# A change to a kernel

A Trainium2 kernel in raw Bass. Each change is traced through the code before it is run; then its result is given, and at the end why.

## The inputs

From the reference program:

~~~python
D_MODEL = 1024
BATCH = 1
SEQ = 512
DEPTH = 1
GRID_W = 64
CTX_LEN = 256
N_ADA = 6
DIFF_HEADS = 8
DIFF_DH = 64
Q_W = 2 * DIFF_HEADS * DIFF_DH
K_W = 2 * DIFF_HEADS * DIFF_DH
V_W = DIFF_HEADS * 2 * DIFF_DH
ATTN_OUT = V_W
Q_BLK = 128
ROPE_BASE = 10000.0
SGU_CHUNK = 128
SGU_GROUPS = 8
SGU_W = 1024
SGU_GROUP_W = SGU_W // SGU_GROUPS
Z_W = 2 * SGU_W
GATE_W = 2 * D_MODEL
IN_W = Q_W + K_W + V_W + Z_W + GATE_W
PEER_HEADS = 8
PEER_N_KEYS = 128
PEER_N_EXPERTS = PEER_N_KEYS * PEER_N_KEYS
PEER_TOPK = 16
PEER_PK_DIM = 128
PEER_Q_DIM = 2 * PEER_PK_DIM
PEER_BLK = 128
RMS_EPS = 1e-6
DEPTH_2 = 2
N_MIXERS = 2
RWKV_HEAD = 64
RWKV_HEADS = D_MODEL // RWKV_HEAD
DECAY_LORA = 64
AAA_LORA = 64
MV_LORA = 32
GATE_LORA = 160
GN_EPS = 64e-5
N_RWKV_BRANCHES = 6
ATT_HEADS = 16
QK_HEAD = 64
V_HEAD = 64
Q_LORA = 256
KV_LORA = 128
IDX_HEADS = 8
IDX_DIM = 64
TOPK_MAX = 256
Q_BLOCK = 128
DSA_IN = Q_LORA + KV_LORA + IDX_DIM + IDX_HEADS
REL_BUCKETS = 32
REL_MAX_DIST = 128
def setup_inputs(seed=0):
    out = dict(first_inputs(seed))
    for name, value in second_inputs(seed + 1).items():
        if name != "x":
            out[name + "_2"] = value
    return out
def setup_inputs(seed=0):
    import zlib
    import numpy as np
    out = dict(_drawn_inputs(seed))
    spreads = {}
    factors = {'g_pre_mix': 4.968,
     'g_post_mix': 6.045,
     'g_post_ffn': 8.0,
     'b_gate': 8.0,
     'lambda_q1': 4.087,
     'lambda_q2': 8.0,
     'lambda_k2': 3.921,
     'subln_g': 7.364,
     'sgu_ln_g': 7.849,
     'sgu_ln_b': 7.892,
     'sgu_b': 7.763,
     'rwkv_w1_2': 5.348,
     'rwkv_w2_2': 5.242,
     'rwkv_a0_2': 5.475,
     'rwkv_k_k_2': 8.0,
     'rwkv_k_a_2': 5.014,
     'rwkv_lnx_g_2': 8.0,
     'rwkv_lnx_b_2': 8.0,
     'dsa_q_norm_g_2': 8.0,
     'dsa_kv_norm_g_2': 8.0,
     'dsa_kidx_g_2': 8.0,
     'dsa_kidx_b_2': 8.0,
     'ffn_conv_b_2': 5.959}
    for name, (base, spread) in spreads.items():
        noise = np.random.default_rng([zlib.crc32(name.encode()), seed]).standard_normal(out[name].shape)
        drawn = base * np.exp(spread * noise) if base else spread * noise
        out[name] = __import__('jax').numpy.asarray(drawn.astype(out[name].dtype))
    for name, factor in factors.items():
        out[name] = (out[name] * factor).astype(out[name].dtype)
    return out
~~~

## The kernel

This version passes the check below. Parts that the changes do not touch are left out, as marked.

~~~python
from contextlib import ExitStack, contextmanager
import numpy as np
import concourse.bass as bass
from concourse import mybir
F32 = mybir.dt.float32
F32R = mybir.dt.float32r
U32 = mybir.dt.uint32
ALU = mybir.AluOpType
ACT = mybir.ActivationFunctionType
AX = mybir.AxisListType
P = 128
D = 1024
T = 512
CTX = 256
KD = D // P
TT = T // P
W = 512
HEADS = 16
DH = 64
LK = T + CTX
# ... lines 21 to 30 left out
def phase(nc, *names, also=()):
    with ExitStack() as ctx:
        sems = [ctx.enter_context(nc.semaphore(n, num=SEM_BASE + i)) for i, n in enumerate(names)]
        yield sems
        first = min([SEM_BASE, *(sem.num for sem in also)])
        nc.all_engine_barrier(sems_to_clear=range(first, SEM_BASE + len(names)))
def gather_semaphores(nc, ctx, table, slots):
    first = GATHER_BASE[table]
    return [ctx.enter_context(nc.semaphore(f"{table}{n}_rows_loaded", num=first + n)) for n in range(slots)]
class Steps:
    def __init__(self, eng, sem):
        self.eng, self.sem, self.n = eng, sem, 0
    def __call__(self, ins, wait=True):
        ins.then_inc(self.sem, 1)
# ... lines 45 to 49 left out
def tensors(nc, ctx):
    def sb(name, shape, dt=F32):
        return ctx.enter_context(nc.sbuf_tensor(name, shape, dt, allow_name_mangling=True))
    def ps(name, shape, dt=F32):
        return ctx.enter_context(nc.psum_tensor(name, shape, dt, allow_name_mangling=True))
    return sb, ps
def root_reciprocal(pool, steps, out, src, eps, mhalf):
    steps(pool.tensor_scalar(out, src, eps, None, ALU.add))
    return pool.tensor_tensor(out, out, mhalf, ALU.pow)
def over_partitions(row):
    return row.to_broadcast([P, row.shape[1]])
def product3(pe, out, left, right, start, stop):
    pe.matmul(out, left[0], right[0], start=start, stop=False)
    pe.matmul(out, left[0], right[1], start=False, stop=False)
    return pe.matmul(out, left[1], right[0], start=False, stop=stop)
def split_pair(nc, ctx, name, tokens=T):
    sb, _ = tensors(nc, ctx)
    return tuple(sb(f"{name}_{part}", [P, KD, tokens], F32R) for part in ("hi", "lo"))
def split_lo(dve, split, i, acc, hi_done, copied):
    cols = slice(i * P, (i + 1) * P)
    dve.wait_ge(hi_done, i + 1)
    dve.tensor_tensor(split[1][:, :, cols], acc[:, i % 2], split[0][:, :, cols].bitcast(F32), ALU.subtract).then_inc(copied, 1)
def diff_attention(nc, d, split, kept, kept_loaded):
    VH = 8
# ... lines 74 to 87 stand in the diff
        hold = sb("at_hold", [P, (TT + KT) * D + P])
        v = sb("at_v", [P, KT, D])
        qT = sb("at_qT", [P, KD, T])
        kT = sb("at_kT", [P, KD, LK])
        lam4 = sb("at_lam4", [P, 4, DH])
        lam = sb("at_lam", [P, 8])
        gs = sb("at_gs", [P, P])
        tmp = sb("at_tmp", [P, 2, DH])
        e = sb("at_e", [P, 2, 2, LK])
        a = sb("at_a", [P, 2, LK])
# ... lines 98 to 146 stand in the diff
                            rows = slice(DH * c, DH * c + DH)
                            lhs = qT[rows, h, i * P:(i + 1) * P]
                            pe.matmul(sc[:, c, 0:W], lhs, kT[rows, h, 0:W], start=True, stop=True)
                            pe.matmul(sc[:, c, W:LK], lhs, kT[rows, h, W:LK], start=True,
                                      stop=True).then_inc(scores_done, 1)
                    if 2 <= n <= N + 1:
                        m = n - 2
                        pe.wait_ge(probs_done, m + 1)
# ... lines 155 to 197 stand in the diff
                        for c in range(2):
# ... lines 199 to 229 stand in the diff
                step.wait()
                dve.sem_inc(lam_summed, 1)
# ... lines 232 to 238 stand in the diff
                    step(dve.scalar_tensor_tensor(rs[:, 1, m:m + 1], rs[:, 1, m:m + 1], lam[:, 5:6], st[:, m, 2:3],
                                                  ALU.mult, ALU.mult))
                    if m >= 2:
                        dve.wait_ge(probs_turned, m - 1)
# ... lines 243 to 278 stand in the diff
    U, V, GA, GS, Y = 3 * D, 4 * D, 5 * D, 6 * D, 0
    first_col = [V, V + W, U, U + W, D, D + W, 2 * D, 2 * D + W, 0, W, GA, GA + W, GS, GS + W, Y, Y + W]
    KV, Q = (4, 5, 6, 7), (8, 9)
    tiles = [6 if b in KV else 4 for b in range(NB)]
    before = [sum(tiles[:b]) for b in range(NB + 1)]
    bank_at = [before[b] + (2 + G if b > 4 else 0) + (2 * TT if b > Q[-1] else 0) for b in range(NB)]
    SUM = bank_at[4] + tiles[4]
    MIX, TURN = SUM + 2, bank_at[Q[-1]] + tiles[Q[-1]]
    copied_before = [sum(tiles[4:b]) for b in range(NB + 1)]
    stores = [b for b in range(NB) if b in KV + Q + (10, 11, 14, 15)]
    stored_before = {b: sum(tiles[c] for c in stores if c < b) for b in stores}
    with phase(nc, "r0_loaded", "r1_loaded", "r2_loaded", "r3_loaded", "r4_loaded", "r5_loaded", "r6_loaded", "r7_loaded",
               "s0_stored", "s1_stored", "s2_stored", "s3_stored", "s4_stored", "s5_stored", "s6_stored", "s7_stored",
               "small_loaded", "w_hi", "w_lo", "slice_used", "unit_done", "gelu_done", "averaged", "rooted", "v_done", "mixed",
               "gated", "turned", "hi_done", "lo_done", "copied", "ga_done", "gs_done", "rotated", "c_loaded", "silu_done",
               "x0_loaded", "x1_loaded", "x2_loaded", "x3_loaded", "x4_loaded", "x5_loaded",
               "a0_loaded", "a1_loaded", "a2_loaded", "a3_loaded", "a0_begun", "a1_begun", "a2_begun", "a3_begun", "squared", "row_rooted", "row_scaled", "row_turned", "row_out",
               "mod_summed", "mod_out", "mod_turned", "mod_added", "h_hi", "h_full", "h_lo",
               "m0_loaded", "m1_loaded", "m2_loaded", "m3_loaded", "added_up", "late_summed", "late_row", "late_stored",
               "pool_steps", "dve_steps") as (
            r0_loaded, r1_loaded, r2_loaded, r3_loaded, r4_loaded, r5_loaded, r6_loaded, r7_loaded,
            s0_stored, s1_stored, s2_stored, s3_stored, s4_stored, s5_stored, s6_stored, s7_stored,
            small_loaded, w_hi, w_lo, slice_used, unit_done, gelu_done, averaged, rooted, v_done, mixed,
            gated, turned, hi_done, lo_done, copied, ga_done, gs_done, rotated, c_loaded, silu_done,
            x0_loaded, x1_loaded, x2_loaded, x3_loaded, x4_loaded, x5_loaded,
            a0_loaded, a1_loaded, a2_loaded, a3_loaded, a0_begun, a1_begun, a2_begun, a3_begun, squared, row_rooted, row_scaled, row_turned, row_out,
            mod_summed, mod_out, mod_turned, mod_added, h_hi, h_full, h_lo,
            m0_loaded, m1_loaded, m2_loaded, m3_loaded, added_up, late_summed, late_row, late_stored,
            pool_steps, dve_steps), ExitStack() as ctx:
        sb, ps = tensors(nc, ctx)
        with ExitStack() as own:
            early, _ = tensors(nc, own)
            ada = [early("ip_ada", [P, 2, KD, W])]
        with ExitStack() as own:
# ... lines 313 to 316 left out
        with ExitStack() as own:
            early, _ = tensors(nc, own)
            rows = early("ip_rows", [P, XT, D])
            xT = early("ip_xT", [P, KD, LK])
        h = split_pair(nc, ctx, "ip_h", LK)
        with ExitStack() as own:
# ... lines 323 to 334 left out
        st = sb("ip_st", [P, TT, 2, 6])
        mv = sb("ip_mv", [P, TT, 2])
        rs = sb("ip_rs", [P, TT])
        mhalf = sb("ip_mhalf", [P, 1])
        ident = sb("ip_ident", [P, P])
        rope = sb("ip_rope", [P, 2, TT, DH])
# ... lines 341 to 348 left out
        ss = sb("ip_ss", [P, XT])
# ... lines 350 to 353 left out
        acc = ps("ip_acc", [P, 8, W])
        junk = stage[:, 0:2].rearrange("p a w -> p (a w)")
        gs = z[:, :, D:2 * D]
# ... lines 357 to 383 left out
        def used(eng, n):
            b, k = divmod(n, KD)
# ... lines 386 to 389 left out
        def cols(b):
            return slice(first_col[b] % D, first_col[b] % D + W)
        def row_turn(i):
            return acc[:, i % 2 * 2:i % 2 * 2 + 2, :].rearrange("p b w -> p (b w)").rearrange("p (k t) -> p k t", k=KD)
        def side(u):
            return slice(CTX, LK) if u == 0 else slice(0, CTX)
        turned_tiles = [(b, t) for b in (4, 5) for t in range(2, 6)] + [(b, t) for b in Q for t in range(TT)]
        with nc.Block() as block:
            @block.sync
            def _(sp):
                def load(n):
                    b, k = divmod(n, KD)
# ... lines 402 to 405 left out
                def store(b):
                    for t in range(tiles[b]):
                        n = stored_before[b] + t
                        rows = slice(t * P, (t + 1) * P)
# ... lines 410 to 420 left out
                def load_piece(j):
                    k, q = divmod(j, 4)
# ... lines 423 to 429 left out
                sp.dma_start(ident[:], d["ident"]).then_inc(c_loaded, 16)
                sp.dma_start(bcol[:], d["b_cols"]).then_inc(c_loaded, 16)
                sp.dma_start(gcol[:], d["g_cols"]).then_inc(c_loaded, 16)
                for n in range(AB):
                    for u in range(2):
                        half = slice(u * KD // 2, (u + 1) * KD // 2)
# ... lines 436 to 439 left out
                for b in range(NB + 2):
                    for k in range(KD):
# ... lines 442 to 448 left out
                        if n == NB * KD - 1:
# ... lines 450 to 452 left out
                            sp.dma_start(kept[2][:], d["ident"]).then_inc(kept_loaded[0], 16)
# ... lines 454 to 466 left out
            def _(pe):
                def product(b):
                    xh, xl = s if b >= 14 else h
                    start = 0 if b in KV or b >= 14 else CTX
                    for k in range(KD):
# ... lines 472 to 477 left out
                        for t in range(tiles[b]):
                            if k == 0:
                                free(pe, bank_at[b] + t)
                            tok = slice(start + t * P, start + (t + 1) * P)
# ... lines 482 to 503 left out
                def turn_rows(n):
                    pe.wait_ge(row_scaled, n + 1)
                    if n >= 2:
                        pe.wait_ge(row_out, n - 1)
                    for k in range(KD):
                        mm = pe.transpose(row_turn(n)[:, k, :], rows[:, row_order[n], k * P:(k + 1) * P], ident[:])
                    mm.then_inc(row_turned, 1)
# ... lines 511 to 519 left out
                for b in range(NB):
# ... lines 521 to 531 left out
                    if b == 4:
                        pe.wait_ge(small_loaded, 112)
# ... lines 534 to 538 left out
                    if b == Q[-1]:
                        pe.wait_ge(gated, G)
                        for i in range(TT):
# ... lines 542 to 545 left out
                            mm.then_inc(turned, 1)
            @block.scalar
            def _(act):
# ... lines 549 to 553 left out
                def scale_rows(n):
                    i = row_order[n]
                    act.wait_ge(row_rooted, n + 1)
                    act.activation(rows[:, i], rows[:, i], ACT.Copy, scale=rstd[:, i:i + 1]).then_inc(row_scaled, 1)
                def split_h(u, k):
                    act.activation(h[0][:, k, side(u)], xT[:, k, side(u)], ACT.Identity, bias=vec[:, k, u:u + 1],
                                   scale=gain[:, k, u:u + 1]).then_inc(h_hi, 1)
                act.wait_ge(c_loaded, 64)
                act.activation(cs[:], cc[:], ACT.Silu).then_inc(silu_done, 1)
                for n, i in enumerate(row_order):
                    act.wait_ge(x_loaded[i], 16)
                    if n:
                        act.wait_ge(squared, n)
                    act.activation(junk, rows[:, i], ACT.Square, scale=D ** -0.5, accum_out=ss[:, i:i + 1]).then_inc(squared, 1)
# ... lines 568 to 578 left out
                act.dma_start(ws[:], d["sgu_wT"]).then_inc(small_loaded, 16)
                act.dma_start(bs[:], d["sgu_bT"]).then_inc(small_loaded, 16)
                act.dma_start(gv[:], over_partitions(d["sgu_ln_g"])).then_inc(small_loaded, 16)
                act.dma_start(bv[:], over_partitions(d["sgu_ln_b"])).then_inc(small_loaded, 16)
                act.dma_start(bg[:], over_partitions(d["b_gate"])).then_inc(small_loaded, 16)
                act.dma_start(rope[:], d["rope"]).then_inc(small_loaded, 16)
                act.dma_start(late[:], d["b_late"]).then_inc(small_loaded, 16)
# ... lines 586 to 588 left out
                for b in range(NB):
# ... lines 590 to 597 left out
                    if b == Q[-1]:
                        act.wait_ge(late_stored, 16)
                        for i in range(TT):
                            act.wait_ge(turned, i + 1)
# ... lines 602 to 607 left out
                    if b in (12, 13):
                        for t in range(TT):
                            act.wait_ge(copied, copied_before[b] + t + 1)
                            act.activation(gs[:, t, cols(b)], gs[:, t, cols(b)], ACT.Sigmoid).then_inc(gs_done, 1)
            @block.gpsimd
            def _(pool):
                steps = Steps(pool, pool_steps)
                steps(pool.memset(mhalf[:], -0.5))
                steps(pool.memset(xhalf[:], -0.5))
                for n, i in enumerate(row_order):
                    pool.wait_ge(squared, n + 1)
                    root_reciprocal(pool, steps, rstd[:, i:i + 1], ss[:, i:i + 1], 1e-6, xhalf[:, i:i + 1]).then_inc(row_rooted, 1)
                for n in range(NB * KD):
                    pool.wait_ge(w_hi, n + 1)
                    pool.tensor_tensor(wl[:, n % RING], raw[:, n % RING], wh[:, n % RING].bitcast(F32),
                                       ALU.subtract).then_inc(w_lo, 1)
                    if n == 5 * KD - 1:
                        for i in range(TT):
                            pool.wait_ge(averaged, i + 1)
                            root_reciprocal(pool, steps, rs[:, i:i + 1], mv[:, i, 1:2], 1e-5, mhalf[:]).then_inc(rooted, 1)
            @block.vector
            def _(dve):
# ... lines 630 to 669 left out
                def lower_h(u, k):
# ... lines 671 to 674 left out
                    dve.tensor_tensor(h[1][:, k, side(u)], at, h[0][:, k, side(u)].bitcast(F32), ALU.subtract).then_inc(h_lo, 1)
# ... lines 676 to 701 left out
                dve.wait_ge(small_loaded, 112)
                for i in range(TT):
                    v = z[:, i, D:2 * D]
                    dve.wait_ge(gelu_done, TT + i + 1)
                    for half in range(2):
                        step(dve.bn_stats(st[:, i, half, :], v[:, half * W:(half + 1) * W]), wait=False)
                    step.wait()
                    dve.bn_aggr(mv[:, i, :], st[:, i].rearrange("p s c -> p (s c)")).then_inc(averaged, 1)
                for i in range(TT):
# ... lines 711 to 714 left out
                    dve.scalar_tensor_tensor(v, v, rs[:, i:i + 1], bv[:], ALU.mult, ALU.add).then_inc(v_done, 1)
# ... lines 716 to 728 left out
                for i in range(TT):
                    at = slice(i * P, (i + 1) * P)
                    dve.wait_ge(hi_done, i + 1)
                    dve.tensor_tensor(s[1][:, :, at], turn(i), s[0][:, :, at].bitcast(F32), ALU.subtract).then_inc(lo_done, 1)
# ... lines 733 to 738 left out
                for b in (14, 15):
                    for t in range(TT):
                        dve.wait_ge(unit_done, before[b] + t + 1)
                        dve.wait_ge(gs_done, (b - 14) * TT + t + 1)
                        dve.tensor_tensor(place(b, t), bank(bank_at[b] + t), gs[:, t, cols(b)], ALU.mult).then_inc(copied, 1)
def mix_and_query(nc, d, x, keys_in, keys_loaded):
    CR, QB = 16, 4
    with phase(nc, "a0_loaded", "a1_loaded", "a2_loaded", "a3_loaded", "o0_loaded", "o1_loaded", "c0_loaded", "c1_loaded", "c2_loaded",
# ... lines 747 to 755 left out
        sb, ps = tensors(nc, ctx)
        xh, xl = x
        xr = sb("mq_x", [P, D])
        rows = sb("mq_rows", [P, 2, D])
# ... lines 760 to 763 left out
        st = sb("mq_st", [P, TT, 4])
        mhalf = sb("mq_mhalf", [P, 1])
        ident = sb("mq_ident", [P, P])
# ... lines 767 to 808 left out
        with nc.Block() as block:
            @block.sync
            def _(sp):
# ... lines 812 to 881 left out
                for n in range(7, QB * TT):
                    store_q(n)
                    if n == 10:
                        sp.wait_ge(o_done, TT)
# ... lines 886 to 894 left out
            def _(pe):
# ... lines 896 to 910 left out
                def turn_rows(n, j):
                    pe.wait_ge(rows_ready, j + 1)
                    for k in range(KD):
                        mm = pe.transpose(turn(n)[:, k, :], rows[:, j % 2, k * P:(k + 1) * P], ident[:])
                    mm.then_inc(turned, 1)
# ... lines 916 to 978 left out
            def _(act):
# ... lines 980 to 982 left out
                def o_split(k):
                    act.wait_ge(o_loaded[k % 2], 16 * (k // 2 + 1))
                    act.activation(oh[:, k], raw[:, k % 2], ACT.Copy).then_inc(o_hi, 1)
# ... lines 986 to 996 left out
                def copy_hi(n, i, j):
                    act.wait_ge(turned, j + 1)
                    act.activation(xh[:, :, tok(i)], turn(n), ACT.Copy).then_inc(hi_done, 1)
                def square_y(i):
                    act.wait_ge(o_done, i + 1)
                    if i:
                        act.wait_ge(summed, 2 * i)
                    act.activation(halves(junk[:]), pair(O[i]), ACT.Square, scale=D ** -0.5,
                                   accum_out=st[:, i, 0:1]).then_inc(summed, 1)
                def square_x(i):
                    act.wait_ge(x_done, i + 1)
                    act.wait_ge(summed, 2 * i + 1)
                    act.activation(junk[:], xs[i][:], ACT.Square, scale=D ** -0.5, accum_out=st[:, i, 2:3]).then_inc(summed, 1)
# ... lines 1010 to 1064 left out
            def _(pool):
                steps = Steps(pool, pool_steps)
# ... lines 1067 to 1073 left out
                def root(i, at):
# ... lines 1075 to 1100 left out
            def _(dve):
                step = Steps(dve, dve_steps)
                def combine(i):
                    c = rows[:, i % 2]
                    dve.wait_ge(a_done, i + 1)
                    dve.wait_ge(gates_loaded, 32 * (i + 1))
                    if i >= 2:
                        dve.wait_ge(turned, i - 1)
                    step(dve.tensor_tensor(halves(c), pair(A[i]), halves(gates[:, 0]), ALU.mult))
                    dve.tensor_tensor(c, c, gates[:, 1], ALU.add).then_inc(rows_ready, 1)
                    dve.wait_ge(rows_ready, i + 1)
                    dve.sem_inc(combined, 1)
# ... lines 1113 to 1152 left out
PH = 8
TK = 16
NK = 128
HK = PH * TK
SEG = 2 * PH
# ... lines 1158 to 1171 left out
    sb, _ = tensors(nc, ctx)
# ... lines 1173 to 1179 left out
def expert_scores(nc, d, x, ut, ut_loaded, total, picked, weight, n_loaded, keyed, first):
# ... lines 1181 to 1192 left out
    with phase(nc, "u0_loaded", "u1_loaded", "u2_loaded", "u3_loaded", "u_hi", "u_lo", "h_done", "gelu_done",
# ... lines 1194 to 1205 left out
        sb, ps = tensors(nc, ctx)
        xh, xl = x
        hb = ps("ex_hb", [P, 2, T])
        with ExitStack() as own:
            sb, ps = tensors(nc, own)
            q = sb("ec_q", [P, 2, SEG, NK])
            junk = sb("ec_junk", [P, 2, NK])
            ss = sb("ec_ss", [P, TT, SEG])
            mhalf = sb("ec_mhalf", [P, SEG])
            keys = sb("ec_keys", [P, 2, NK])
            qT = sb("ec_qT", [P, SEG, P])
# ... lines 1217 to 1226 left out
            part = sb("ec_part", [P, 4, PH, TK], U32)
# ... lines 1228 to 1231 left out
            sc = ps("ec_sc", [P, SEG, NK])
        with ExitStack() as own:
            sb, ps = tensors(nc, own)
# ... lines 1235 to 1238 left out
        sb, ps = tensors(nc, ctx)
# ... lines 1240 to 1245 left out
        ident = sb("ec_ident", [P, P])
# ... lines 1247 to 1257 left out
        with nc.Block() as block:
# ... lines 1259 to 1264 left out
                def step(at, n):
                    sp.wait_ge(u_lo, at + 1)
                    load_u(at + SLOTS, n % SLOTS)
                    store(at - LATE, n - LATE)
# ... lines 1269 to 1364 left out
            def _(act):
# ... lines 1366 to 1375 left out
                def square(i):
                    act.wait_ge(loaded[i], 16)
                    for g in range(SEG):
                        if i * SEG + g >= 2:
                            act.wait_ge(squared, i * SEG + g - 1)
                        act.activation(junk[:, g % 2, :], q[:, i % 2, g, :], ACT.Square, scale=NK ** -0.5,
                                       accum_out=ss[:, i, g:g + 1]).then_inc(squared, 1)
# ... lines 1383 to 1476 left out
            def _(pool):
                steps = Steps(pool, pool_steps)
# ... lines 1479 to 1484 left out
                def root(i):
# ... lines 1486 to 1511 left out
            def _(dve):
# ... lines 1513 to 1558 left out
                def heads(rows):
# ... lines 1560 to 1647 left out
def expert_sums(nc, d, total, picked, weight, n_loaded, keyed, ready, next_in, next_loaded, rows_stored):
# ... lines 1649 to 1652 left out
    with phase(nc, "e0_loaded", "e1_loaded", "v0_loaded", "v1_loaded", "v_hi", "v_lo", "gated", "act_hi", "act_lo", "key_done",
# ... lines 1654 to 1658 left out
        sb, ps = tensors(nc, ctx)
# ... lines 1660 to 1669 left out
        ident = sb("jn_ident", [P, P])
        junk = sb("jn_junk", [P, 2, D])
        st = sb("jn_st", [P, TT, 2])
        mhalf = sb("jn_mhalf", [P, 1])
# ... lines 1674 to 1686 left out
        with nc.Block() as block:
# ... lines 1688 to 1754 left out
            def _(act):
# ... lines 1756 to 1768 left out
                def square(i):
                    if i:
                        act.wait_ge(out_done, i)
                    else:
                        act.wait_ge(summed, NK + 1)
                    if i >= 2:
                        act.wait_ge(squared, i - 1)
                    act.activation(junk[:, i % 2], y_row(i), ACT.Square, scale=D ** -0.5, accum_out=st[:, i, 0:1]).then_inc(squared, 1)
# ... lines 1777 to 1789 left out
            def _(pool):
                steps = Steps(pool, pool_steps)
# ... lines 1792 to 1842 left out
        sb, _ = tensors(nc, own)
# ... lines 1844 to 1854 left out
def projected_ffn(nc, d, x, w, n, x_in, x_out, first, onward=None, onward_loaded=None, bias_stored=None):
# ... lines 1856 to 1865 left out
    with phase(nc, "p0_loaded", "p1_loaded", "p2_loaded", "p3_loaded", "p_hi", "p_lo", "rows_loaded", "vec_loaded", "tile_done",
# ... lines 1867 to 1876 left out
        sb, ps = tensors(nc, ctx)
# ... lines 1878 to 1881 left out
        ident = sb("pf_ident", [P, P])
        st = sb("pf_st", [P, 2, TT, 2, 6])
        mv = sb("pf_mv", [P, 2, TT, 2])
        rs = sb("pf_rs", [P, 2, TT])
        mhalf = sb("pf_mhalf", [P, 2])
# ... lines 1887 to 1917 left out
        order = [b for half in (1, 0) for b in range(half * 4, half * 4 + 4)]
# ... lines 1919 to 1935 left out
        with nc.Block() as block:
# ... lines 1937 to 1985 left out
            def _(pe):
# ... lines 1987 to 1992 left out
                def turn_rows(i, ready, done):
                    pe.wait_ge(ready, i + 1)
                    for k in range(KD):
                        mm = pe.transpose(turn(i)[:, k, :], xr[:, i, k * P:(k + 1) * P], ident[:])
                    mm.then_inc(done, 1)
# ... lines 1998 to 2088 left out
            def _(act):
                def split(count, u):
                    act.wait_ge(w_loaded[u], count * 32)
                    act.activation(wh[:, u], raw[:, u], ACT.Copy).then_inc(w_hi, 1)
                def copy_hi(i):
                    act.wait_ge(turned, i + 1)
                    act.activation(xh[:, :, tok(i)], turn(i), ACT.Copy).then_inc(hi_done, 1)
# ... lines 2096 to 2106 left out
                with act.Fori(0, C // 2) as i:
                    for u in range(2):
                        act.wait_ge(h_done, i * 2 + u + 1)
                        for s in range(2):
                            act.wait_ge(up_done, i * 4 + 2 * u + s + 1)
                            ch = bass.ds(i * 2 + (u + s * C), 1)
                            act.activation(cv[:, u, s, :], up[:, u, s, :], ACT.Identity, bias=cb[:, ch],
                                           scale=cw[:, ch, 2]).then_inc(base_done, 1)
# ... lines 2115 to 2150 left out
            def _(pool):
                steps = Steps(pool, pool_steps)
                def split(b, u):
                    pool.wait_ge(w_hi, b + 1)
                    pool.tensor_tensor(wl[:, u], raw[:, u], wh[:, u].bitcast(F32), ALU.subtract).then_inc(w_lo, 1)
                def root(j, i, ready, done):
# ... lines 2157 to 2260 left out
RC = 64
NC_ = T // RC
LOG_DECAY = -float(np.exp(-0.5))
def rwkv_inputs(nc, d, given, low_loaded, rows_stored, carried, gates, stored, slot_loaded, masks_loaded):
# ... lines 2265 to 2267 left out
    with phase(nc, "small_loaded", "w0_loaded", "w1_loaded", "mixed", "low_done", "low_ready",
# ... lines 2269 to 2272 left out
        sb, ps = tensors(nc, ctx)
# ... lines 2274 to 2295 left out
        with nc.Block() as block:
# ... lines 2297 to 2382 left out
            def _(act):
# ... lines 2384 to 2393 left out
                with act.Fori(0, KD // 2) as i:
                    for u in range(2):
# ... lines 2396 to 2399 left out
                        for j, what in enumerate(ORDER):
                            act.wait_ge(bank_done, i * 12 + (6 * u + j + 1))
                            if what in (3, 4):
                                out = a5[:, u, what]
                                ins = act.activation(out, acc[:, j, :], ACT.Sigmoid, bias=w0[:, what - 3, q])
# ... lines 2405 to 2453 left out
                        def step(ins, wait=True):
                            nonlocal steps
                            ins.then_inc(dve_steps, 1)
                            steps += 1
                            if wait:
                                dve.wait_ge(dve_steps, base + steps)
# ... lines 2460 to 2523 left out
        sb, ps = tensors(nc, ctx)
        bonus, gate, norm = gates
        _, ar01, bk01, vT01, mask2, lmask, emask, eye, ident, _, _ = carried
# ... lines 2527 to 2562 left out
        heads = [slice(RC * c, RC * c + RC) for c in range(2)]
# ... lines 2564 to 2568 left out
        split = [(c, e, c ^ turn) for turn in range(2) for e in range(NC_) for c in range(2)]
# ... lines 2570 to 2908 left out
        sb, ps = tensors(nc, ctx)
# ... lines 2910 to 2921 left out
        heads = [slice(RC * c, RC * c + RC) for c in range(2)]
# ... lines 2923 to 3066 left out
        sb, _ = tensors(nc, ctx)
# ... lines 3068 to 3071 left out
AH = 16
# ... lines 3073 to 3082 left out
        sb, ps = tensors(nc, ctx)
# ... lines 3084 to 3119 left out
    N = AH * TT
# ... lines 3121 to 3125 left out
    def job(n):
        return n % AH, n // AH
# ... lines 3128 to 3135 left out
        sb, ps = tensors(nc, ctx)
        r = sb("ck_r", [P, 2, T])
        sc = sb("ck_sc", [P, TT, T])
        top = sb("ck_top", [P, 2, 8])
        tb = sb("sa_tb", [P, AH, T])
        ident = sb("sa_ident", [P, P])
# ... lines 3142 to 3145 left out
        st = sb("sa_st", [P, N, 2])
        rs = sb("sa_rs", [P, N])
        rows = sb("sa_rows", [P, TT, D])
# ... lines 3149 to 3311 left out
        sb, _ = tensors(nc, ctx)
        o = {"qT": sb("so_qT", [P, KD, T]), "kT": sb("so_kT", [P, KD, T]), "v": sb("so_v", [P, TT, D]),
             "qiT": sb("so_qiT", [P, IH // 2, T]), "kiT": sb("so_kiT", [P, T]), "wi": sb("so_wi", [P, TT, IH]),
             "am": sb("so_am", [P, TT, T])}
# ... lines 3316 to 3337 left out
        sb, _ = tensors(nc, ctx)
# ... lines 3339 to 3349 left out
        sb, _ = tensors(nc, own)
# ... lines 3351 to 3397 left out
    c = {"ident": np.eye(P, dtype=f), "iota": np.tile(np.arange(P, dtype=f), (P, 1))}
# ... lines 3399 to 3467 left out
~~~

## The check

Each version is built for the chip and then run in the instruction-level simulator with its race detector on. The run must end, and the outputs must be finite and agree with the reference within bounds. A version can fail by a data race, a semaphore race, a deadlock, NaN or inf, wrong values, a read of memory that it has not written, or a refusal by the build. The simulator fills memory that was never written with NaN and refuses most reads of bytes that still belong to an earlier tile.

## Change 1, to the kernel above

~~~diff
--- before.py
+++ after.py
@@ -74,14 +74,16 @@
     KT = LK // P
     SCALE = DH ** -0.5
     N = VH * TT
-    with phase(nc, "small_loaded", "turned", "turn_copied",
+    PAIRS = N // 2
+    TURN_LAG = 8
+    with phase(nc, "lam_loaded", "gain_loaded", "turned", "turn_copied",
                "lam_summed", "lam_exp", "turn_out", "v_loaded", "scores_done", "max_done", "exp_done",
-               "probs_done", "probs_turned", "probs_copied", "o_done", "o_copied", "squared", "rooted", "rows_done",
-               "o_turned", "o_hi", "o_out", "pool_steps", "dve_steps") as (
-            small_loaded, turned, turn_copied, lam_summed, lam_exp,
+               "probs_done", "probs_turned", "probs_copied", "o_done", "o_copied", "squared", "rows_done", "gain_ready",
+               "last_rooted", "last_rows_done", "q_turned", "q_out", "o_turned", "o_hi", "o_out", "pool_steps", "dve_steps") as (
+            lam_loaded, gain_loaded, turned, turn_copied, lam_summed, lam_exp,
             turn_out, v_loaded, scores_done, max_done, exp_done, probs_done, probs_turned, probs_copied,
-            o_done, o_copied, squared, rooted, rows_done, o_turned, o_hi, o_out, pool_steps,
-            dve_steps), ExitStack() as ctx:
+            o_done, o_copied, squared, rows_done, gain_ready, last_rooted, last_rows_done, q_turned, q_out, o_turned, o_hi, o_out,
+            pool_steps, dve_steps), ExitStack() as ctx:
         sb, ps = tensors(nc, ctx)
         q, k, ident = kept
         keys_kept, queries_kept = kept_loaded
@@ -98,49 +100,107 @@
         aT = sb("at_aT", [P, 2, LK])
         st = sb("at_st", [P, N, 4])
         rs = sb("at_rs", [P, 2, N])
-        mhalf = sb("at_mhalf", [P, VH])
+        mhalf = sb("at_mhalf", [P, 2])
         o = sb("at_o", [P, TT, D])
-        ss = sb("at_ss", [P, TT, VH])
+        ss = sb("at_ss", [P, N])
         sc = ps("at_sc", [P, 2, 1024])
-        tr = [ps("at_tr", [P, 1024]), ps("at_ops", [P, 1024])]
-        order = [("c", 0), ("c", 1), ("k", 0), ("k", 1), ("k", 2), ("k", 3), ("q", 0), ("q", 1), ("q", 2), ("q", 3)]
+        tr = ps("at_tr", [P, 1024])
+        ops = ps("at_ops", [P, W])
+        pairs = ps("at_pairs", [P, 2, 2, P])
+        order = [("c", 0), ("c", 1), ("k", 0), ("k", 1), ("k", 2), ("k", 3), ("q", 0)]
+        first_turns = 4
         def tile_of(what, i):
             if what == "q":
                 return q[:, i], qT[:, :, i * P:(i + 1) * P]
             j = i if what == "c" else 2 + i
             return k[:, j], kT[:, :, j * P:(j + 1) * P]
+        def turned_to(n, c):
+            if n % 4 < 2:
+                return sc[:, n % 4, c * P:(c + 1) * P]
+            if n % 4 == 2:
+                return tr[:, c * P:(c + 1) * P]
+            if c < 4:
+                return ops[:, c * P:(c + 1) * P]
+            return pairs[:, c // 2 % 2, c % 2, :]
         def turned_out(n):
-            return tr[n % 2][:].rearrange("p (k t) -> p k t", k=KD)
+            if n % 4 < 2:
+                return (sc[:, n % 4].rearrange("p (k t) -> p k t", k=KD), slice(0, KD)),
+            if n % 4 == 2:
+                return (tr[:].rearrange("p (k t) -> p k t", k=KD), slice(0, KD)),
+            return ((ops[:].rearrange("p (k t) -> p k t", k=4), slice(0, 4)),
+                    (pairs[:].rearrange("p u k t -> p (u k) t"), slice(4, KD)))
+        def job(n):
+            return divmod(n, VH)
+        def out_of(m):
+            return ops[:, (m % 2) * P:(m % 2 + 1) * P]
+        def query_pair(j):
+            return 1 + j // (VH // 2), j % (VH // 2)
+        def rows_pair(p):
+            i, g = divmod(p, VH // 2)
+            return [o[:, i, h * P:(h + 1) * P] for h in (2 * g, 2 * g + 1)]
+        def pair_at(p):
+            if p == PAIRS - 1:
+                return tr[:, 0:2 * P].rearrange("p (k t) -> p k t", k=2)
+            return pairs[:, 1]
+        def split_at(part, p):
+            i, g = divmod(p, VH // 2)
+            return split[part][:, 2 * g:2 * g + 2, i * P:(i + 1) * P]
         with nc.Block() as block:
             @block.sync
             def _(sp):
-                sp.dma_start(lam4[:], d["lambda4"].to_broadcast([P, 4 * DH])).then_inc(small_loaded, 16)
-                sp.dma_start(gs[:], over_partitions(d["subln_g"])).then_inc(small_loaded, 16)
+                sp.dma_start(lam4[:], d["lambda4"].to_broadcast([P, 4 * DH])).then_inc(lam_loaded, 16)
+                sp.dma_start(gs[:], over_partitions(d["subln_g"])).then_inc(gain_loaded, 16)
                 sp.dma_start(v[:], d["kv"].rearrange("(t p) n -> p t n", p=P)[:, :, D:2 * D]).then_inc(v_loaded, 16)
             @block.gpsimd
             def _(pool):
                 steps = Steps(pool, pool_steps)
                 steps(pool.memset(mhalf[:], -0.5))
-                for i in range(TT):
-                    pool.wait_ge(squared, N - TT + i + 1)
-                    root_reciprocal(pool, steps, ss[:, i], ss[:, i], 1e-6, mhalf[:]).then_inc(rooted, 1)
+                pool.wait_ge(gain_ready, 1)
+                for p in range(PAIRS):
+                    at = slice(2 * p, 2 * p + 2)
+                    pool.wait_ge(squared, 2 * p + 2)
+                    root = root_reciprocal(pool, steps, ss[:, at], ss[:, at], 1e-6, mhalf[:])
+                    if p == PAIRS - 1:
+                        root.then_inc(last_rooted, 1)
+                        continue
+                    steps(root)
+                    for u, rows in enumerate(rows_pair(p)):
+                        steps(pool.tensor_scalar(rows, rows, ss[:, 2 * p + u:2 * p + u + 1], None, ALU.mult))
+                        ins = pool.tensor_tensor(rows, rows, gs[:], ALU.mult)
+                    ins.then_inc(rows_done, 1)
             @block.tensor
             def _(pe):
+                def turn_queries(j):
+                    i, g = query_pair(j)
+                    for u in range(2):
+                        h = 2 * g + u
+                        mm = pe.transpose(pairs[:, 0, u, :], q[:, i, h * P:(h + 1) * P], ident[:])
+                    mm.then_inc(q_turned, 1)
+                def turn_rows(p):
+                    if p == PAIRS - 1:
+                        pe.wait_ge(last_rows_done, 1)
+                    else:
+                        pe.wait_ge(rows_done, p + 1)
+                    for u, rows in enumerate(rows_pair(p)):
+                        mm = pe.transpose(pair_at(p)[:, u], rows, ident[:])
+                    mm.then_inc(o_turned, 1)
                 pe.wait_ge(keys_kept, 32)
                 for n, (what, i) in enumerate(order):
                     if (what, i) == ("q", 0):
                         pe.wait_ge(queries_kept, 16)
-                    if n >= 2:
-                        pe.wait_ge((turn_copied, turn_out)[n % 2], n // 2)
+                    if n >= first_turns:
+                        pe.wait_ge((turn_copied, turn_out)[n % 2], (n - first_turns) // 2 + 1)
                     rows = tile_of(what, i)[0]
                     for c in range(KD):
-                        mm = pe.transpose(tr[n % 2][:, c * P:(c + 1) * P], rows[:, c * P:(c + 1) * P], ident[:])
+                        mm = pe.transpose(turned_to(n, c), rows[:, c * P:(c + 1) * P], ident[:])
                     mm.then_inc(turned, 1)
-                pe.wait_ge(turn_copied, len(order) // 2)
+                pe.wait_ge(turn_copied, (len(order) + 1) // 2)
                 pe.wait_ge(turn_out, len(order) // 2)
                 for n in range(N + 3):
                     if n < N:
-                        h, i = divmod(n, TT)
+                        i, h = job(n)
+                        if i and h % 2 == 0:
+                            pe.wait_ge(q_out, (n - VH) // 2 + 1)
                         for c in range(2):
                             if n:
                                 pe.wait_ge(exp_done, 2 * (n - 1) + c + 1)
@@ -155,43 +215,61 @@
                         if m:
                             pe.wait_ge(probs_copied, m)
                         for c in range(KT):
-                            mm = pe.transpose(tr[0][:, c * P:(c + 1) * P], a[:, m % 2, c * P:(c + 1) * P], ident[:])
+                            mm = pe.transpose(tr[:, c * P:(c + 1) * P], a[:, m % 2, c * P:(c + 1) * P], ident[:])
                         mm.then_inc(probs_turned, 1)
+                    if n % 2 == 0:
+                        j, p = n // 2, (n - TURN_LAG) // 2
+                        if j and j <= (N - VH) // 2:
+                            pe.wait_ge(q_out, j)
+                        if p > 0:
+                            pe.wait_ge(o_out, p)
+                        if j < (N - VH) // 2:
+                            if j == 0:
+                                pe.wait_ge(queries_kept, 16)
+                            turn_queries(j)
+                        if p >= 0:
+                            turn_rows(p)
                     if n == 3:
                         pe.wait_ge(v_loaded, 16)
                     if n >= 3:
                         m = n - 3
-                        h = m // TT
+                        h = job(m)[1]
                         pe.wait_ge(probs_copied, m + 1)
-                        if m >= 2:
-                            pe.wait_ge(o_copied, m - 1)
+                        if m:
+                            pe.wait_ge(o_copied, m)
                         for c in range(KT):
-                            mm = pe.matmul(tr[1][:, (m % 2) * W:(m % 2) * W + P], aT[:, m % 2, c * P:(c + 1) * P],
+                            mm = pe.matmul(out_of(m), aT[:, m % 2, c * P:(c + 1) * P],
                                            v[:, c, h * P:(h + 1) * P], start=(c == 0), stop=(c == KT - 1))
                         mm.then_inc(o_done, 1)
-                pe.wait_ge(o_copied, N)
-                for i in range(TT):
-                    pe.wait_ge(rows_done, i + 1)
-                    if i >= 2:
-                        pe.wait_ge(o_out, i - 1)
-                    for c in range(KD):
-                        mm = pe.transpose(tr[i % 2][:, c * P:(c + 1) * P], o[:, i, c * P:(c + 1) * P], ident[:])
-                    mm.then_inc(o_turned, 1)
+                for p in range((N + 2 - TURN_LAG) // 2 + 1, PAIRS):
+                    if p < PAIRS - 1:
+                        pe.wait_ge(o_out, p)
+                    turn_rows(p)
             @block.scalar
             def _(act):
                 def square(m):
-                    h, i = divmod(m, TT)
+                    i, h = job(m)
                     act.wait_ge(o_copied, m + 1)
                     act.activation(q[:, i, h * P:(h + 1) * P], o[:, i, h * P:(h + 1) * P], ACT.Square, scale=P ** -0.5,
-                                   accum_out=ss[:, i, h:h + 1]).then_inc(squared, 1)
+                                   accum_out=ss[:, m:m + 1]).then_inc(squared, 1)
+                def copy_queries(j):
+                    i, g = query_pair(j)
+                    act.wait_ge(q_turned, j + 1)
+                    if 2 * j >= TURN_LAG:
+                        act.wait_ge(o_turned, j - TURN_LAG // 2 + 1)
+                    act.activation(qT[:, 2 * g:2 * g + 2, i * P:(i + 1) * P], pairs[:, 0], ACT.Copy, scale=-SCALE).then_inc(q_out, 1)
+                def copy_hi(p):
+                    act.wait_ge(o_turned, p + 1)
+                    act.activation(split_at(0, p), pair_at(p), ACT.Copy).then_inc(o_hi, 1)
                 for n in range(0, len(order), 2):
                     what, i = order[n]
                     act.wait_ge(turned, n + 1)
-                    act.activation(tile_of(what, i)[1], turned_out(n), ACT.Copy,
-                                   scale=-SCALE if what == "q" else 1.0).then_inc(turn_copied, 1)
+                    for at, heads in turned_out(n):
+                        ins = act.activation(tile_of(what, i)[1][:, heads], at, ACT.Copy, scale=-SCALE if what == "q" else 1.0)
+                    ins.then_inc(turn_copied, 1)
                 act.wait_ge(lam_summed, 1)
                 act.activation(lam[:, 2:4], lam[:, 0:2], ACT.Exp).then_inc(lam_exp, 1)
-                for n in range(N + 2):
+                for n in range(N + 3):
                     if n < N:
                         if n >= 2:
                             act.wait_ge(probs_done, n - 1)
@@ -199,31 +277,32 @@
                             act.wait_ge(max_done, 2 * n + c + 1)
                             act.activation(e[:, n % 2, c], sc[:, c, 0:LK], ACT.Exp, bias=st[:, n, c:c + 1], scale=-1.0,
                                            accum_out=st[:, n, 2 + c:3 + c]).then_inc(exp_done, 1)
-                    if n >= 2:
+                    if 2 <= n <= N + 1:
                         m = n - 2
                         act.wait_ge(probs_turned, m + 1)
                         if m >= 2:
                             act.wait_ge(o_done, m - 1)
-                        act.activation(aT[:, m % 2], tr[0][:, 0:LK], ACT.Copy).then_inc(probs_copied, 1)
-                    if n >= 6:
-                        square(n - 6)
-                for m in range(N - 4, N):
-                    square(m)
-                for i in range(TT):
-                    act.wait_ge(o_turned, i + 1)
-                    act.activation(split[0][:, :, i * P:(i + 1) * P], tr[i % 2][:].rearrange("p (k t) -> p k t", k=KD),
-                                   ACT.Copy).then_inc(o_hi, 1)
+                        act.activation(aT[:, m % 2], tr[:, 0:LK], ACT.Copy).then_inc(probs_copied, 1)
+                    if n % 2 == 0:
+                        if n // 2 < (N - VH) // 2:
+                            copy_queries(n // 2)
+                        if n >= TURN_LAG:
+                            copy_hi((n - TURN_LAG) // 2)
+                    if n >= 4:
+                        square(n - 4)
+                square(N - 1)
+                for p in range((N + 2 - TURN_LAG) // 2 + 1, PAIRS):
+                    copy_hi(p)
             @block.vector
             def _(dve):
                 step = Steps(dve, dve_steps)
                 for n in range(1, len(order), 2):
                     what, i = order[n]
                     dve.wait_ge(turned, n + 1)
-                    if what == "q":
-                        dve.tensor_scalar(tile_of(what, i)[1], turned_out(n), -SCALE, None, ALU.mult).then_inc(turn_out, 1)
-                    else:
-                        dve.tensor_copy(tile_of(what, i)[1], turned_out(n)).then_inc(turn_out, 1)
-                dve.wait_ge(small_loaded, 32)
+                    for at, heads in turned_out(n):
+                        ins = dve.tensor_copy(tile_of(what, i)[1][:, heads], at)
+                    ins.then_inc(turn_out, 1)
+                dve.wait_ge(lam_loaded, 16)
                 for c in range(2):
                     step(dve.tensor_tensor_reduce(tmp[:, c], lam4[:, 2 * c], lam4[:, 2 * c + 1], 1.0, 0.0,
                                                   ALU.mult, ALU.add, lam[:, c:c + 1]), wait=False)
@@ -232,7 +311,8 @@
                 dve.wait_ge(lam_exp, 1)
                 step(dve.tensor_tensor(lam[:, 4:5], lam[:, 3:4], lam[:, 2:3], ALU.subtract))
                 step(dve.tensor_scalar(lam[:, 5:6], lam[:, 4:5], -0.2, None, ALU.add))
-                step(dve.tensor_scalar(gs[:], gs[:], 0.8, None, ALU.mult))
+                dve.wait_ge(gain_loaded, 16)
+                dve.tensor_scalar(gs[:], gs[:], 0.8, None, ALU.mult).then_inc(gain_ready, 1)
                 def combine(m):
                     dve.wait_ge(exp_done, 2 * m + 2)
                     step(dve.reciprocal(rs[:, :, m], st[:, m, 2:4]))
@@ -243,36 +323,30 @@
                     dve.scalar_tensor_tensor(a[:, m % 2], e[:, m % 2, 1], rs[:, 1, m:m + 1], e[:, m % 2, 0], ALU.mult,
                                              ALU.add).then_inc(probs_done, 1)
                 def copy_o(m):
-                    h, i = divmod(m, TT)
+                    i, h = job(m)
                     dve.wait_ge(o_done, m + 1)
-                    dve.tensor_scalar(o[:, i, h * P:(h + 1) * P], tr[1][:, (m % 2) * W:(m % 2) * W + P],
-                                      rs[:, 0, m:m + 1], None, ALU.mult).then_inc(o_copied, 1)
-                for n in range(N):
-                    for c in range(2):
-                        dve.wait_ge(scores_done, 2 * n + c + 1)
-                        dve.tensor_reduce(st[:, n, c:c + 1], sc[:, c, 0:LK], AX.X, ALU.min).then_inc(max_done, 1)
-                    if n:
+                    dve.tensor_scalar(o[:, i, h * P:(h + 1) * P], out_of(m), rs[:, 0, m:m + 1], None, ALU.mult).then_inc(o_copied, 1)
+                def rest(p):
+                    dve.wait_ge(o_hi, p + 1)
+                    dve.tensor_tensor(split_at(1, p), pair_at(p), split_at(0, p).bitcast(F32), ALU.subtract).then_inc(o_out, 1)
+                for n in range(N + 3):
+                    if n < N:
+                        for c in range(2):
+                            dve.wait_ge(scores_done, 2 * n + c + 1)
+                            dve.tensor_reduce(st[:, n, c:c + 1], sc[:, c, 0:LK], AX.X, ALU.min).then_inc(max_done, 1)
+                    if 1 <= n <= N:
                         combine(n - 1)
-                    if n >= 4:
-                        copy_o(n - 4)
-                def rest(i):
-                    at = slice(i * P, (i + 1) * P)
-                    dve.wait_ge(o_hi, i + 1)
-                    dve.tensor_tensor(split[1][:, :, at], tr[i % 2][:].rearrange("p (k t) -> p k t", k=KD),
-                                      split[0][:, :, at].bitcast(F32), ALU.subtract).then_inc(o_out, 1)
-                combine(N - 1)
-                for m in range(N - 4, N):
-                    copy_o(m)
-                dve.wait_ge(o_copied, N)
-                for i in range(TT):
-                    dve.wait_ge(rooted, i + 1)
-                    for h in range(VH):
-                        rows = o[:, i, h * P:(h + 1) * P]
-                        ins = dve.scalar_tensor_tensor(rows, rows, ss[:, i, h:h + 1], gs[:], ALU.mult, ALU.mult)
-                    ins.then_inc(rows_done, 1)
-                    if i:
-                        rest(i - 1)
-                rest(TT - 1)
+                    if n >= 3:
+                        copy_o(n - 3)
+                    if n % 2 == 0 and n >= TURN_LAG:
+                        rest((n - TURN_LAG) // 2)
+                dve.wait_ge(last_rooted, 1)
+                dve.wait_ge(gain_ready, 1)
+                for u, rows in enumerate(rows_pair(PAIRS - 1)):
+                    ins = dve.scalar_tensor_tensor(rows, rows, ss[:, N - 2 + u:N - 1 + u], gs[:], ALU.mult, ALU.mult)
+                ins.then_inc(last_rows_done, 1)
+                for p in range((N + 2 - TURN_LAG) // 2 + 1, PAIRS):
+                    rest(p)
 def input_products(nc, d, kept, kept_loaded):
     RING, NB, G = 8, 16, 8
     XT, AB, LP = LK // P, 4, 4
~~~

### Trace

1. Hunks, in order.
- Semaphores: `small_loaded` splits into `lam_loaded` and `gain_loaded`; `rooted` goes; `gain_ready`, `last_rooted`, `last_rows_done`, `q_turned`, `q_out` arrive. `PAIRS` = 16, `TURN_LAG` = 8, `N` = 32.
- Buffers: `mhalf` [P,2], `ss` [P,32], PSUM `tr`, `ops`, `pairs`; `order` has 7 entries; `job` gives (i, h). GpSimd scales rows of `o`. TensorE gains `turn_queries` and `turn_rows`.
- TensorE loop: even trips write `pairs`; outputs go to `out_of(m)`; the tail covers p = 14, 15. ScalarE gains `copy_queries` and `copy_hi`.
- ScalarE loop runs to n = 34; VectorE opening copies keys only.
- `gs` scaling signals `gain_ready`.
- VectorE loop runs to n = 34, scales the last pair, and runs `rest`.

2. Names and space. Both `phase` lists hold 28 names in the same order. `sc` takes 8192 bytes a partition, `tr` 4096, `ops` 2048, `pairs` 2·2·128·4 = 2048. The sum is 16384, exactly eight banks, each tensor a whole number of banks. GpSimd touches only `o`, `ss`, `gs` and `mhalf`, all in SBUF. `rest` has one PSUM input.

3. Opening transposes. n = 0 fills `sc[:,0]` (ScalarE copies), n = 1 `sc[:,1]` (VectorE), n = 2 `tr` (ScalarE), n = 3 `ops` and `pairs` (VectorE). For c = 4..7 the target is `pairs[0,0]`, `[0,1]`, `[1,0]`, `[1,1]`, which matches `"p (u k) t"` for heads 4..7. Is a reused bank free? n = 4 waits `turn_copied` 1, n = 5 `turn_out` 1, n = 6 `turn_copied` 2, each the copy of n − 4. The closing waits are 4 and 3, equal to copies 0, 2, 4, 6 and 1, 3, 5. The one query tile, n = 6, falls on ScalarE and gets `-SCALE`. The n = 3 copy is two instructions with the increment on the second. The Trainium skill, "PSUM — Partial Sum Buffer", states that the ScalarE and VectorE queues are strict FIFO, so the first runs ahead of it, and the copies of n = 5 follow before 3 is reached.

4. Late queries. Who writes `qT` for i ≥ 1 before the scores? n = 8 waits `q_out` 1, which is j = 0: i = 1, heads 0 and 1. n = 18 waits 6, j = 5: i = 2, heads 2 and 3. n = 30 waits 12, j = 11: i = 3, heads 6 and 7. An odd head follows its even partner. Can `square(m)` overwrite `q[:, i, h]` before `turn_queries` reads it? It waits `o_copied` m + 1, which descends from the scores of m, which waited on `q_out`, which waited on `q_turned`. The read comes first.

5. The `ops` bank. Both `out_of` slots share one bank, and the same page warns that disjoint columns of one bank still collide. TensorE now has `if m: pe.wait_ge(o_copied, m)`, so m = 1 waits for copy 0 and m = 31 for copy 30. `copy_o(m)` waits `o_done` m + 1. Writer and reader alternate strictly. `start=(c == 0)` opens each group, and only one group is open at a time.

6. The `pairs` bank, shared by three engines.
- n = 0: TensorE has passed `turn_out` 3, so the opening copy is finished. `copy_queries(0)` waits `q_turned` 1.
- n = 2, 4, 6: waits `q_out` 1, 2, 3.
- n = 8 (j = 4, p = 0): waits `q_out` 4, writes queries, then rows. Could ScalarE read the queries while the rows are written? `act.wait_ge(o_turned, j - TURN_LAG // 2 + 1)` is 1, which holds it back.
- `rest(0)` waits `o_hi` 1, raised by `copy_hi(0)`, queued behind `copy_queries(4)`.
- n = 10: TensorE waits `q_out` 5 and `o_out` 1, covering both readers.
- n = 24: waits `q_out` 12 and `o_out` 8, with no query turn. n = 34: waits `o_out` 13.
- Tail: p = 14 waits `o_out` 14.
No two engines meet in this bank.

7. p = 15 skips the `o_out` wait and writes `tr[:, 0:256]`. The last reader of `tr` is the `aT` copy of m = 31, and TensorE waited `probs_copied` 32 at n = 34. Then `copy_hi(15)` waits `o_turned` 16 and `rest(15)` waits `o_hi` 16. The skipped wait protected `pairs`, which p = 15 leaves alone.

8. GpSimd. For p = 0 it waits `squared` 2, which implies `o_copied` 2, finished reads of `o`, and written `ss[:, 0:2]`; `mhalf` matches that width. `rows_pair(5)` is i = 1, heads 2 and 3, that is m = 10, 11 = 2p, 2p + 1. `steps(root)` and `steps(pool.tensor_scalar(...))` precede their readers; the waiting body of `Steps` is left out. The u = 0 multiply by `gs` carries no increment. Is it done at `rows_done`? The Trainium skill, "GPSIMD Engine Reference", says each core serves its own partitions and starts an instruction after finishing its share of the previous one, and completion needs all eight cores. So the later completion covers it. `gs` is guarded by `gain_ready` on both engines.

9. Removed waits. `dve.wait_ge(o_copied, N)` is gone, but `last_rooted` follows `squared` 32, which follows `o_copied` 32. `small_loaded` 32 becomes two waits of 16, each on one DMA. `last_rooted` and `last_rows_done` each have one incrementer, so no count mixes engines. The product rows·`ss`·`gs` is unchanged.

10. Cycles. TensorE trip n needs `probs_done` n − 1 and `o_copied` n − 3 (VectorE trip n − 1), `exp_done` and `probs_copied` (ScalarE trip n − 1), `q_out` and `o_out` (trip n − 2). It needs `rows_done` p + 1, hence `squared` n − 6, from ScalarE trip n − 3; for n = 8 that is `square(1)` at trip 5. ScalarE trip n needs TensorE trip n, VectorE's reductions at the head of trip n, and `o_copied` n − 3 from trip n − 1. VectorE's `copy_o(n - 3)` and `rest` need TensorE and ScalarE trip n, neither of which waits on them. At the end, `copy_o(31)` precedes `square(31)`, then `last_rooted`, then `last_rows_done`. p = 14 needs only `squared` 30 and `rest(13)`, which VectorE issues before that wait. Totals: `squared` 32, `rows_done` 15, `o_turned`, `o_hi` and `o_out` 16. Every wait points backwards.

11. `split` is now written from trip 8 on. `split_at(0, 15)` is k = 6, 7, columns 384..511, and the 16 pairs cover the whole tensor. The caller's allocation of `split` is left out.

12. Weighing. No step reached a fault. The riskiest new access is the ScalarE read of `pairs[:, 0]` beside the TensorE write of `pairs[:, 1]`, closed by `act.wait_ge(o_turned, j - TURN_LAG // 2 + 1)`. Next is the shared `ops` bank, closed by `pe.wait_ge(o_copied, m)`. The version should pass.

Verdict before the run: it passes the check (chance of passing: 82 in 100).

### Result

The version passed the check. It also gave the right result on a Trainium2 chip.

## Why change 1 passed

A near version failed with a data race:

~~~text
PsumBankConflict: PSUM bank conflict (core 0): Activation READ(at_pairs_4045) and the earlier PE WRITE(at_pairs_4045) both use PSUM bank 7, partitions 0-31, and nothing orders them: the earlier instruction is PE instruction #2048 and engine Activation is only synchronized with PE instructions through #2046.
Prior Instruction I-4456 :  PE Matmult out=[dt.float32@at_pairs_4045_set+384:[[512, 128], [1, 128]]] in=[dt.float32@at_ident_56_set:[[128, 128], [1, 128]], dt.float32@at_o_4040_set+128:[[4096, 128], [1, 128]]] start_tensor_calc=True stop_tensor_calc=True is_transpose=True tile_size=(128, 128) tile_position=(0, 0)  update:S[o_turned]++1
[cut]
~~~

From that version to this one:

~~~diff
--- before.py
+++ after.py
@@ -256,4 +256,6 @@
                     i, g = query_pair(j)
                     act.wait_ge(q_turned, j + 1)
+                    if 2 * j >= TURN_LAG:
+                        act.wait_ge(o_turned, j - TURN_LAG // 2 + 1)
                     act.activation(qT[:, 2 * g:2 * g + 2, i * P:(i + 1) * P], pairs[:, 0], ACT.Copy, scale=-SCALE).then_inc(q_out, 1)
                 def copy_hi(p):
~~~

The weakest place is `pairs`, [P, 2, 2, P] in fp32: 2048 bytes a partition, one PSUM bank. On the even trips n = 8 to 22, TensorE runs `turn_queries(j)` into `pairs[:, 0]` and at once `turn_rows(p)` into `pairs[:, 1]`. `q_turned` covers only the two query transposes.

The rule comes from the Trainium skill, "PSUM — Partial Sum Buffer": two engines in one bank and quadrant collide even on disjoint columns. The message applies the same rule.

In the near version `copy_queries` waited on `q_turned` alone. The message names a ScalarE read of `at_pairs` against a TensorE transpose into `at_pairs` +384, which is `pairs[:, 1, 1]`, from `at_o` +128, carrying `o_turned`. That is the second transpose of `turn_rows(0)`, at n = 8. ScalarE was ordered through #2046 and the write is #2048, two instructions later, which fits the two row transposes. The reader's line is cut, but the code leaves only `copy_queries(4)`: TensorE waits `q_out` 4 before these writes, which covers the earlier query copies, and `copy_hi(0)` waits `o_turned` 1.

The added `act.wait_ge(o_turned, j - TURN_LAG // 2 + 1)` gives 1 for j = 4 and 8 for j = 11, always p + 1 of the same trip. TensorE's next writes there wait on `q_out` and `o_out`. The near version on a chip: not run.

The trace in hindsight. Step 6 decided it: at n = 8 it asked whether ScalarE could read the queries while the rows were written, and closed that with the `o_turned` wait, value 1. The near version's message confirms that risk.

Step 8 rested on the left-out waiting body of `Steps`, and step 11 on the left-out allocation of `split`; the pass settles both for the check. Step 3 argued the first copy's completion from queue order; the run reported no race there.

To carry over. When two uses are packed into one PSUM bank, as `pairs[:, 0]` and `pairs[:, 1]` are, check that each reader waits for the last TensorE write into that bank in the trip, not just for the write of its own columns, or that TensorE waits for the reader before it writes into that bank again.
